# A change to a kernel

A Trainium2 kernel in raw Bass. Each change is traced through the code before it is run; then its result is given, and at the end why.

## The inputs

From the reference program:

~~~python
D_MODEL = 1024
BATCH = 1
SEQ = 256
DEPTH = 2
N_MIXERS = 3
CHUNK = 64
D_FF = 2816
LN_EPS = 1e-5
NORM_EPS = 1e-6
DN_ALPHA = (2 * DEPTH) ** 0.25
DN_BETA = (8 * DEPTH) ** -0.25
GLA_HEADS = 4
GLA_DK = D_MODEL // (2 * GLA_HEADS)
GLA_DV = D_MODEL // GLA_HEADS
GLA_KEY = GLA_HEADS * GLA_DK
GLA_VAL = GLA_HEADS * GLA_DV
GLA_RANK = 16
GLA_TAU = 16.0
GLA_SPLITS = (GLA_KEY, GLA_KEY, GLA_VAL, GLA_VAL, GLA_RANK)
RET_HEADS = 4
RET_DK = D_MODEL // RET_HEADS
RET_DV = 2 * D_MODEL // RET_HEADS
RET_KEY = RET_HEADS * RET_DK
RET_VAL = RET_HEADS * RET_DV
RET_SPLITS = (RET_KEY, RET_KEY, RET_VAL, RET_VAL)
ROPE_BASE = 10000.0
SSD_INNER = 2 * D_MODEL
SSD_HEADDIM = 64
SSD_HEADS = SSD_INNER // SSD_HEADDIM
SSD_GROUPS = 4
SSD_HPG = SSD_HEADS // SSD_GROUPS
SSD_STATE = 128
SSD_CONV = 4
SSD_CONV_DIM = SSD_INNER + 2 * SSD_GROUPS * SSD_STATE
SSD_SPLITS = (SSD_INNER, SSD_CONV_DIM, SSD_HEADS)
N_LAYERS_A = len(range(0, DEPTH, N_MIXERS))
DEPTH_2 = 1
HEAD_DIM = 64
def setup_inputs(seed=0):
    out = dict(first_inputs(seed))
    for name, value in second_inputs(seed + 1).items():
        if name != "x":
            out[name + "_2"] = value
    return out
def setup_inputs(seed=0):
    import zlib
    import numpy as np
    out = dict(_drawn_inputs(seed))
    spreads = {}
    factors = {'gla_b_gate': 5.616,
     'gla_norm_g': 8.0,
     'ret_norm_g': 24.624,
     'b_forget_2': 64.0,
     'ln1_b_2': 2.925,
     'ln2_b_2': 2.869}
    for name, (base, spread) in spreads.items():
        noise = np.random.default_rng([zlib.crc32(name.encode()), seed]).standard_normal(out[name].shape)
        drawn = base * np.exp(spread * noise) if base else spread * noise
        out[name] = __import__('jax').numpy.asarray(drawn.astype(out[name].dtype))
    for name, factor in factors.items():
        out[name] = (out[name] * factor).astype(out[name].dtype)
    return out
~~~

## The kernel

This version passes the check below. Parts that the changes do not touch are left out, as marked.

~~~python
from contextlib import ExitStack
import concourse.bass as bass
import numpy as np
from concourse import mybir
F32 = mybir.dt.float32
F32R = mybir.dt.float32r
U32 = mybir.dt.uint32
ALU = mybir.AluOpType
ACT = mybir.ActivationFunctionType
AX_X = mybir.AxisListType.X
P = 128
D = 1024
TOK = 256
TB = TOK // P
KC = D // P
# ... lines 16 to 22 left out
GLA_HEADS, GLA_DK, GLA_DV, GLA_RANK, GLA_TAU = 4, 128, 256, 16, 16.0
# ... lines 24 to 52 left out
def build(nc, io):
    ctx = ExitStack()
    with ctx:
        def sb(name, shape, dt=F32, where=ctx):
            return where.enter_context(nc.sbuf_tensor(name, shape, dt))
# ... lines 58 to 68 left out
        g_bg = sb("gla_b_gate", [P, GLA_HEADS])
# ... lines 70 to 75 left out
        x_hi, x_lo = x_both[:, :, 0, :], x_both[:, :, 1, :]
# ... lines 77 to 82 left out
        bank = ctx.enter_context(nc.psum_tensor("psum", [P, 8, NCOL], F32))
# ... lines 84 to 93 left out
        with ExitStack() as ph:
            g_qT = sb("gla_qT", [P, GLA_HEADS, TOK], F32, ph)
            g_kT = sb("gla_kT", [P, GLA_HEADS, TOK], F32, ph)
            g_v = sb("gla_v", [P, TB, D], F32, ph)
            g_r = sb("gla_r", [P, TB, D], F32, ph)
            g_z = sb("gla_z", [P, GLA_HEADS, TOK], F32, ph)
            g_t = sb("gla_t", [P, GLA_HEADS, TOK], F32, ph)
            g_cum = sb("gla_cum", [P, GLA_HEADS, TOK], F32, ph)
            g_up = sb("gla_exp_cum", [P, GLA_HEADS, TOK], F32, ph)
            g_dn = sb("gla_exp_minus_cum", [P, GLA_HEADS, TOK], F32, ph)
            g_end = sb("gla_exp_to_end", [P, GLA_HEADS, TOK], F32, ph)
            g_kend = sb("gla_k_end", [P, TB, GLA_HEADS * GLA_DK], F32, ph)
            g_s = sb("gla_scores", [P, TB, GLA_HEADS, P], F32, ph)
            g_state = sb("gla_state", [P, 3, GLA_HEADS, GLA_DV], F32, ph)
            g_tail = sb("gla_w_low", [P, KC, P], F32, ph)
            g_tail_hi = sb("gla_w_low_hi", [P, KC, P], F32R, ph)
# ... lines 110 to 116 stand in the diff
            chunk_mask = g_cst[:, TOK:TOK + GLA_HEADS * P]
        with ExitStack() as ph:
            r_qk = sb("ret_qkT", [P, 2, KC, TOK], F32, ph)
            r_v = sb("ret_v", [P, TB, 2 * D], F32, ph)
            r_g = sb("ret_g", [P, TB, 2 * D], F32, ph)
            r_rot = sb("ret_rot", [P, 2, 2, 2, TOK], F32, ph)
# ... lines 123 to 174 left out
        turned, turned_hi, operand_ready = sem("turned"), sem("turned_hi"), sem("operand_ready")
# ... lines 176 to 178 left out
        dve_step, pool_step, act_step = sem("dve_step"), sem("pool_step"), sem("act_step")
        out_stored = sem("out_stored")
        gla_loaded, ret_loaded, att_loaded = sem("gla_loaded"), sem("ret_loaded"), sem("att_loaded")
# ... lines 182 to 186 left out
        upd_ready, state_ready, gla_o = sem("upd_ready"), sem("state_ready"), sem("gla_o")
        ss_ready, gate_ready, mixed = sem("ss_ready"), sem("gate_ready"), sem("mixed")
# ... lines 189 to 191 left out
        unit_copied = sem("unit_copied")
# ... lines 193 to 205 left out
        pairs = [work[:, 0:2, :], work[:, 2:4, :]]
        quarter_pair = [pairs[0], pairs[0], pairs[1], pairs[0]]
        ret_hi = lambda c: r_hi2[:, c:c + 2, :] if c < KC else x_hi[:, c - KC:c - KC + 2, :]
        block_acc = lambda tb: acc[:, 2 * tb:2 * tb + 2, :]
# ... lines 210 to 216 left out
        order = ["ln1", "gla", "ln2", "ln3", "ln4", "ret", "ln5", "ln6", "mrg", "ln7"]
        turns, at = {"x": 0}, KC // 2
        for what in order:
            turns[what] = at
# ... lines 221 to 227 left out
        sig_of = lambda half, b: sig[3 if (half, b) == (1, 2) else b]
# ... lines 229 to 231 left out
        def _(sp):
            sp.dma_start(xn[:, 0, :], io["x"][0]).then_inc(x_loaded[0], 16)
            for n in range(RING):
                if n == 2:
                    sp.dma_start(xn[:, 1, :], io["x"][1]).then_inc(x_loaded[1], 16)
                sp.dma_start(raw[:, n, :], io["weights"][n]).then_inc(weight_loaded[n], 16)
            rounds = (N_TILES - RING) // RING
            with sp.Fori(0, rounds) as i:
                for n in range(RING, 2 * RING):
                    src = io["weights"][bass.ds(sp.snap(i * RING + n), 1)].rearrange("a p n -> (a p) n")
                    sp.wait_ge(lo_split, i * RING + (n - RING + 1))
                    sp.dma_start(raw[:, n % RING, :], src).then_inc(weight_loaded[n % RING], 16)
            for n in range(RING * (rounds + 1), N_TILES):
                sp.wait_ge(lo_split, n - RING + 1)
                sp.dma_start(raw[:, n % RING, :], io["weights"][n]).then_inc(weight_loaded[n % RING], 16)
            for tb in range(TB):
                for b in range(2):
                    cols = slice(b * NCOL, (b + 1) * NCOL)
                    sp.wait_ge(xn_ready, 4 * 7 + 2 * tb + b + 1)
                    sp.dma_start(io["out"][tb][:, cols], xn[:, tb, cols]).then_inc(out_stored, 16)
            sp.wait_ge(out_stored, 16 * 2 * TB)
        @block.gpsimd
        def _(pool):
# ... lines 255 to 260 left out
            def inverse_root(out, var, scale, eps, n):
                powers[0] += 1
                pool.wait_ge(var_ready, powers[0])
                link(nc.gpsimd.tensor_scalar(out, var, scale, eps, ALU.mult, ALU.add))
                nc.gpsimd.tensor_tensor(out, out, minus_half[:, 0:n], ALU.pow).then_inc(rstd_ready, 1)
            link(nc.gpsimd.memset(minus_half[:, :], -0.5))
            def split_lo_piece(n, ln):
                s = slot_of(n)
                pool.wait_ge(piece_hi, ln)
                nc.gpsimd.tensor_tensor(w_lo[:, s, 0:POOL_COLS], raw[:, s, 0:POOL_COLS], w_hi[:, s, 0:POOL_COLS].bitcast(F32),
                                        ALU.subtract).then_inc(piece_split, 1)
            def load_rows(ln):
                for j in range(2):
                    pool.dma_start(ln_rows[:, j, :], io["ln_rows"][2 * (ln - 1) + j:2 * (ln - 1) + j + 1, :]
                                   .to_broadcast([P, D])).then_inc(rows_loaded, 16)
            def residual(tb, alpha):
                nc.gpsimd.tensor_scalar(resid[:, tb, :], xn[:, tb, :], alpha, 0.0, ALU.mult, ALU.add).then_inc(resid_ready, 1)
            def layer_norm(ln):
                for tb in range(TB):
                    inverse_root(ln_rstd[:, tb:tb + 1], variance[:, tb:tb + 1], 1.0, LN_EPS, 1)
                    if ln < 8 and tb == 0:
                        pool.wait_ge(xn_ready, 4 * (ln - 1) + 2)
                        split_lo_piece(LAYER_STARTS[ln] + 1, ln)
                if ln < 8:
                    pool.wait_ge(xn_ready, 4 * ln)
                    for tb in range(TB):
                        residual(tb, ALPHA if ln < 6 else ALPHA_2)
                    load_rows(ln + 1)
            for tb in range(TB):
                pool.wait_ge(x_loaded[tb], 16)
                residual(tb, ALPHA)
# ... lines 292 to 310 stand in the diff
            layer_norm(4)
            for u in range(4):
                for j in range(2):
                    pool.wait_ge(rot_ready, 2 * u + j + 1)
                    head = 2 * (u % 2) + j
                    qk = r_qk[:, u // 2, 2 * head:2 * head + 2, :]
                    by_cos, by_sin = r_rot[:, j, 0], r_rot[:, j, 1]
                    nc.gpsimd.tensor_tensor(qk[:, 0, :], by_cos[:, 0, :], by_sin[:, 1, :], ALU.subtract)
                    nc.gpsimd.tensor_tensor(qk[:, 1, :], by_sin[:, 0, :], by_cos[:, 1, :], ALU.add).then_inc(rope_done, 1)
            pool.wait_ge(ret_loaded, 32)
            def head_gain(h):
                pool.wait_ge(unit_copied, 3 + h)
                for tb in range(TB):
                    cols = slice(h * RET_DV, (h + 1) * RET_DV)
                    last = nc.gpsimd.tensor_tensor(r_g[:, tb, cols], r_g[:, tb, cols], r_gain, ALU.mult)
                last.then_inc(gate_ready, 1)
# ... lines 327 to 334 left out
            for br in range(2):
                for g, (tb, heads) in enumerate(groups):
                    pool.wait_ge(weight_ready, 3 * br + g + 1)
                    for h in heads:
                        p = a_p[:, h, block_cols(tb)]
                        last = nc.gpsimd.tensor_scalar(p, p, a_sum[:, tb, h:h + 1], 0.0, ALU.mult, ALU.add)
# ... lines 341 to 344 left out
        def _(act):
# ... lines 346 to 350 left out
            def split_hi(n, i=0, first_piece=False):
# ... lines 352 to 357 left out
                if first_piece:
                    nc.scalar.activation(w_hi[:, s, 0:POOL_COLS], raw[:, s, 0:POOL_COLS], ACT.Copy).then_inc(piece_hi, 1)
                whole = slice(POOL_COLS if first_piece else 0, 2 * D)
                nc.scalar.activation(w_hi[:, s, whole], raw[:, s, whole], ACT.Copy).then_inc(hi_split, 1)
            def turn_hi(what, hi, banks, swap=0):
                for b in banks:
                    act.wait_ge(turned, turns[what] + b + 1)
                    nc.scalar.activation(hi[:, 2 * b:2 * b + 2, :], two(work[:, (b + swap) % 4, :]), ACT.Copy).then_inc(turned_hi, 1)
            def rows_hi(what, tb, banks):
                for b in range(2):
                    act.wait_ge(turned, turns[what] + 2 * tb + b + 1)
                    nc.scalar.activation(x_hi[:, 4 * b:4 * b + 4, tb * P:(tb + 1) * P],
                                         banks[:, b, :].rearrange("p (c t) -> p c t", c=4),
                                         ACT.Copy).then_inc(turned_hi, 1)
            def layer_norm(ln, end):
                for tb in range(TB):
                    act.wait_ge(mean_ready, 2 * (ln - 1) + tb + 1)
                    link(nc.scalar.activation(squares[:, :], xn[:, tb, :], ACT.Square, bias=scaled_mean[:, tb:tb + 1],
                                              scale=D ** -0.5, accum_out=variance[:, tb:tb + 1]))
                    act.sem_inc(var_ready, 1)
                    if ln == 8:
                        continue
                    if tb == 0 and ln != 2:
                        split_hi(end)
                    if tb == 0 and ln == 2:
# ... lines 383 to 385 left out
                    rows_hi(f"ln{ln}", tb, block_acc(tb))
                    if tb == 0 and ln != 2:
                        split_hi(end + 1, first_piece=True)
            def ffn(n0, f):
# ... lines 390 to 393 left out
                def hidden_hi(j, slot, src, i=0):
                    nc.scalar.activation(hid_hi[:, 2 * slot:2 * slot + 2, :], src, ACT.Copy).then_inc(hid_hi_done, 1)
# ... lines 396 to 408 left out
                def summed_step(j, i=0):
# ... lines 410 to 414 left out
                    for at, banks in halves_of(j):
                        nc.scalar.activation(gate_up[:, at:at + 2, :], against_lo(banks), ACT.Copy).then_inc(against_lo_copied, 1)
# ... lines 417 to 427 left out
            def unit(n, u, out, func=ACT.Copy, scale=1.0):
# ... lines 429 to 431 left out
                ins = nc.scalar.activation(out, src, func, scale=scale)
                ins.then_inc(pair_free[u % 2], 1)
                split_hi(n + 4)
            act.dma_start(ident, io["constants"][:, 0, :]).then_inc(ident_loaded, 16)
            rows_hi("x", 0, block_acc(0))
            split_hi(0)
            split_hi(1)
            rows_hi("x", 1, block_acc(1))
            split_hi(2)
            ffn(N_FFN0, 0)
# ... lines 442 to 448 stand in the diff
            nc.scalar.activation(g_tail_hi[:, :, :], g_tail[:, :, :], ACT.Copy).then_inc(tail_hi_done, 1)
            unit(n, 0, g_v[:, :, 0:512])
            act.wait_ge(low_ready, 1)
            nc.scalar.activation(g_low[:, :], acc[0:GLA_RANK, 0, 0:TOK], ACT.Copy).then_inc(low_copied, 1)
            flat = lambda t: t.rearrange("p h t -> p (h t)")
# ... lines 454 to 457 left out
            unit(n + 4, 2, as_pair(g_qT[:, :, :]), scale=GLA_DK ** -0.5)
            act.wait_ge(cum_ready, 1)
            nc.scalar.activation(g_up[:, :, :], g_cum[:, :, :], ACT.Exp, scale=1.0 / GLA_TAU)
            nc.scalar.activation(g_dn[:, :, :], g_cum[:, :, :], ACT.Exp, scale=-1.0 / GLA_TAU)
            nc.scalar.activation(g_end[:, :, :], g_end[:, :, :], ACT.Exp, scale=1.0 / GLA_TAU).then_inc(exp_ready, 1)
            unit(n + 6, 3, as_pair(g_kT[:, :, :]))
            split_hi(n + 11)
# ... lines 465 to 476 stand in the diff
                act.sem_inc(var_ready, 1)
            act.wait_ge(weights_used, n + 10)
            nc.scalar.activation(g_r[:, :, 0:512], pairs[0], ACT.Silu).then_inc(pair_free[0], 1)
            gate_copied(4)
            split_hi(n + 12)
            split_hi(n + 13)
            square_sums(0)
            act.wait_ge(weights_used, n + 12)
# ... lines 485 to 493 stand in the diff
            ffn(N_FFN1, 1)
            layer_norm(3, N_FFN2)
            ffn(N_FFN2, 2)
            act.dma_start(r_cst[:, :], io["ret_constants"]).then_inc(ret_loaded, 16)
            layer_norm(4, N_RET)
# ... lines 499 to 506 left out
            act.dma_start(r_gain, io["ret_gain"].to_broadcast([P, RET_DV])).then_inc(ret_loaded, 16)
# ... lines 508 to 510 left out
            def quarter_hi(h):
                for b in range(2):
                    act.wait_ge(turned, turns["ret"] + 2 * h + b + 1)
                    nc.scalar.activation(ret_hi(4 * h + 2 * b), two(quarter_pair[h][:, b, :]), ACT.Copy).then_inc(turned_hi, 1)
            for u in range(8, 12):
# ... lines 516 to 521 left out
                act.sem_inc(unit_copied, 1)
# ... lines 523 to 531 left out
            act.dma_start(a_tail[:, :, :], io["att_w_small"]).then_inc(att_loaded, 16)
            act.dma_start(a_cst[:, :, :], io["att_constants"]).then_inc(att_loaded, 16)
            act.dma_start(a_bf[:, :], io["b_forget"].to_broadcast([P, HEADS])).then_inc(att_loaded, 16)
            layer_norm(6, N_SEC)
            n = N_SEC
            def part(u, out, scale=1.0, mid=None):
                split_hi(n + 2 * u + 3)
                if mid:
                    mid()
                act.wait_ge(weights_used, n + 2 * u + 2)
                nc.scalar.activation(out, pairs[u % 2], ACT.Copy, scale=scale).then_inc(pair_free[u % 2], 1)
# ... lines 543 to 548 left out
            def copy_sums():
                act.wait_ge(cum_f, 1)
                nc.scalar.activation(a_c[:, :, :], acc[:, 1, 0:TB * HEADS].rearrange("p (t h) -> p t h", t=TB), ACT.Copy)
                nc.scalar.activation(a_cT[:, :], acc[0:HEADS, 0, 0:TOK], ACT.Copy, scale=-1.0).then_inc(cT_copied, 1)
            def softmax_exp(br, g):
                tb, heads = groups[g]
                act.wait_ge(max_ready, 3 * br + g + 1)
                for h in heads:
# ... lines 557 to 559 left out
            def pt_copy(br, heads):
                for h in heads:
                    act.wait_ge(p_turned, 8 * br + h + 1)
                    nc.scalar.activation(a_pt[:, h, :], acc[:, h % 4, 0:CAUSAL], ACT.Copy).then_inc(pt_act, 1)
            def out_hi(br):
                act.wait_ge(o_ready, br + 1)
                nc.scalar.activation(as_pair(a_oh[:, 4 * br:4 * br + 4, :]), acc[:, 0:2, :], ACT.Copy).then_inc(o_hi_done, 1)
            def stick_ln(r):
# ... lines 568 to 570 left out
                link(nc.scalar.activation(a_pt[:, rows, :], a_pt[:, rows, :], ACT.Exp, scale=-1.0))
# ... lines 572 to 576 left out
            def gate(j):
                kind, half, b = merge[j]
# ... lines 579 to 587 left out
            nc.scalar.activation(a_tail_hi[:, :, :], a_tail[:, :, :], ACT.Copy).then_inc(tail_hi_done, 1)
# ... lines 589 to 592 left out
            nc.scalar.activation(a_ki[0:rows, :], acc[0:rows, 0, 0:TOK], ACT.Copy).then_inc(small_copied, 1)
            def copy_small():
                act.wait_ge(small_turned, 1)
                nc.scalar.activation(a_wf[:, :, :], acc[:, 1, 0:64].rearrange("p (t c) -> p t c", t=TB)[:, :, 0:24],
                                     ACT.Copy).then_inc(wf_copied, 1)
# ... lines 598 to 659 left out
            turn_hi("mrg", x_hi, range(2), swap=2)
            split_hi(n + 42)
            turn_hi("mrg", x_hi, range(2, 4), swap=2)
# ... lines 663 to 668 left out
            def hidden2_hi(slot, src):
                nc.scalar.activation(hid_hi[:, 4 * slot:4 * slot + 4, :].rearrange("p (a b) t -> p a (b t)", a=2), src,
                                     ACT.Copy).then_inc(hid_hi_done, 1)
            def ff2_step(s, i=0):
# ... lines 673 to 677 left out
                for at, banks in wide_halves(s):
                    nc.scalar.activation(gate_up[:, at:at + 2, :], against_lo(banks), ACT.Copy).then_inc(against_lo_copied, 1)
# ... lines 680 to 694 left out
        def _(dve):
# ... lines 696 to 702 left out
            def split_lo(n, i=0):
# ... lines 704 to 707 left out
                nc.vector.tensor_tensor(w_lo[:, s, :], raw[:, s, :], w_hi[:, s, :].bitcast(F32),
                                        ALU.subtract).then_inc(lo_split, 1)
            def turn_lo(what, hi, lo, banks, swap=0):
                for b in banks:
                    dve.wait_ge(turned_hi, turns[what] + b + 1)
                    pair = lambda t: t[:, 2 * b:2 * b + 2, :]
                    nc.vector.tensor_tensor(pair(lo), two(work[:, (b + swap) % 4, :]), pair(hi).bitcast(F32),
                                            ALU.subtract).then_inc(operand_ready, 1)
            def rows_lo(what, tb, banks, which=(0, 1)):
                for b in which:
                    dve.wait_ge(turned_hi, turns[what] + 2 * tb + b + 1)
                    part = lambda t: t[:, 4 * b:4 * b + 4, tb * P:(tb + 1) * P]
                    nc.vector.tensor_tensor(part(x_lo), banks[:, b, :].rearrange("p (c t) -> p c t", c=4),
                                            part(x_hi).bitcast(F32), ALU.subtract).then_inc(operand_ready, 1)
            def layer_norm(ln, end, scale):
# ... lines 723 to 728 stand in the diff
                            dve.wait_ge(weights_used, end)
                        else:
                            dve.wait_ge(acc_ready, 3 * (ln - 1) + 2 * tb + b + 1)
                        evacuated = nc.vector.scalar_tensor_tensor(
                            out=xn[:, tb, cols], in0=acc[:, 2 * tb + b, :], scalar=scale, in1=resid[:, tb, cols],
                            op0=ALU.mult, op1=ALU.add, accum_out=row_sum[:, 2 * tb + b:2 * tb + b + 1])
                    link(evacuated)
                    sums = [row_sum[:, 2 * tb + b:2 * tb + b + 1] for b in range(2)]
                    nc.vector.tensor_scalar(scaled_mean[:, tb:tb + 1], sums[0], sums[1], -D ** -1.5,
                                            ALU.add, ALU.mult).then_inc(mean_ready, 1)
                    link(nc.vector.tensor_scalar(minus_mean[:, tb:tb + 1], sums[0], sums[1], -1.0 / D, ALU.add, ALU.mult))
                    halves = [slice(b * NCOL, (b + 1) * NCOL) for b in range(2)]
                    def centre(cols):
                        link(nc.vector.scalar_tensor_tensor(
                            out=resid[:, tb, cols], in0=xn[:, tb, cols], scalar=minus_mean[:, tb:tb + 1],
                            in1=ln_rows[:, 0, cols], op0=ALU.add, op1=ALU.mult))
                    def normalise(cols):
# ... lines 746 to 752 stand in the diff
                    centre(halves[0] if apart else slice(0, D))
                    if ln < 8 and tb == 1:
                        dve.wait_ge(hi_split, end + 2)
                        split_lo_rest(slice(POOL_COLS, POOL_COLS + NCOL))
                    count[0] += 1
                    dve.wait_ge(rstd_ready, count[0])
                    normalise(halves[0])
                    if ln < 8 and tb == 1:
                        dve.wait_ge(piece_split, ln)
                        split_lo_rest(slice(POOL_COLS + NCOL, TILE)).then_inc(lo_split, 1)
                    if apart:
                        centre(halves[1])
                    normalise(halves[1])
                    if ln < 8:
                        if tb == 0 and ln != 2:
                            split_lo(end)
# ... lines 769 to 775 stand in the diff
                def hidden(j, up, i=0):
                    dve.wait_ge(silu_done, i * 3 + j + 1)
                    nc.vector.tensor_tensor(hid[:, 0:2, :], silu_g[:, :, :], up, ALU.mult).then_inc(hid_done, 1)
                def hidden_lo(j, slot, src, i=0):
                    dve.wait_ge(hid_hi_done, i * 3 + j + 1)
                    nc.vector.tensor_tensor(hid_lo[:, 2 * slot:2 * slot + 2, :], src,
                                            hid_hi[:, 2 * slot:2 * slot + 2, :].bitcast(F32),
                                            ALU.subtract).then_inc(hid_ready, 1)
# ... lines 784 to 795 left out
                def summed_step(j, i=0):
# ... lines 797 to 800 left out
                    for part, (at, banks) in enumerate(halves_of(j)):
                        dve.wait_ge(against_lo_copied, i * 6 + 2 * summed_before(f, j) + part + 1)
                        nc.vector.tensor_tensor(gate_up[:, at:at + 2, :], against_hi(banks), gate_up[:, at:at + 2, :],
# ... lines 804 to 815 left out
            rows_lo("x", 0, block_acc(0))
            split_lo(0)
            split_lo(1)
            rows_lo("x", 1, block_acc(1))
# ... lines 820 to 823 left out
            def tail_lo(lo, whole, hi, count):
                dve.wait_ge(tail_hi_done, count)
                nc.vector.tensor_tensor(lo[:, :, :], whole[:, :, :], hi[:, :, :].bitcast(F32), ALU.subtract).then_inc(tail_ready, 1)
            dve.wait_ge(gla_loaded, 16 * 5)
# ... lines 828 to 833 left out
            for h in range(GLA_HEADS):
# ... lines 835 to 837 left out
            nc.vector.scalar_tensor_tensor(out=g_t[:, :, :], in0=g_z[:, :, :], scalar=-1.0, in1=g_z[:, :, :],
                                           op0=ALU.mult, op1=ALU.min).then_inc(naz_ready, 1)
            split_lo(n + 6)
            dve.wait_ge(ln1p_ready, 1)
            link(nc.vector.scalar_tensor_tensor(out=g_z[:, :, :], in0=g_z[:, :, :], scalar=0.0, in1=g_t[:, :, :],
                                                op0=ALU.min, op1=ALU.subtract))
            for h in range(GLA_HEADS):
                last = nc.vector.tensor_tensor_scan(g_cum[:, h, :], chunk_keep, g_z[:, h, :], 0.0, ALU.mult, ALU.add)
            link(last)
            cum_c = g_cum[:, :, :].rearrange("p h (c t) -> p (h c) t", t=CHUNK)
            nc.vector.tensor_tensor(g_end[:, :, :].rearrange("p h (c t) -> p (h c) t", t=CHUNK),
                                    cum_c[:, :, CHUNK - 1:CHUNK].to_broadcast([P, 16, CHUNK]), cum_c,
                                    ALU.subtract).then_inc(cum_ready, 1)
# ... lines 851 to 855 left out
            nc.vector.tensor_tensor(g_qT[:, :, :], g_qT[:, :, :], g_up[:, :, :], ALU.mult)
            nc.vector.tensor_tensor(g_end[:, :, :], g_kT[:, :, :], g_end[:, :, :], ALU.mult)
            nc.vector.tensor_tensor(g_dn[:, :, :], g_kT[:, :, :], g_dn[:, :, :], ALU.mult).then_inc(dec_ready, 1)
# ... lines 859 to 865 left out
            def state(c):
                dve.wait_ge(upd_ready, c + 1)
                src = (block_acc(1) if c == 0 else pairs[0]).rearrange("p a (b v) -> p (a b) v", b=2)
                if c == 0:
                    nc.vector.tensor_copy(g_state[:, 0], src).then_inc(state_ready, 1)
                    return
                dve.wait_ge(state_ready, c)
                for h in range(GLA_HEADS):
                    end = c * CHUNK + CHUNK - 1
                    last = nc.vector.scalar_tensor_tensor(out=g_state[:, c, h, :], in0=g_state[:, c - 1, h, :],
                                                          scalar=g_up[:, h, end:end + 1], in1=src[:, h, :],
                                                          op0=ALU.mult, op1=ALU.add)
                last.then_inc(state_ready, 1)
# ... lines 879 to 900 stand in the diff
            ffn(N_FFN1, 1)
            layer_norm(3, N_FFN2, 0.5)
            ffn(N_FFN2, 2)
            layer_norm(4, N_RET, 0.5)
            n = N_RET
# ... lines 906 to 908 left out
            for u in range(4):
# ... lines 910 to 912 left out
                for j in range(2):
# ... lines 914 to 916 left out
                    nc.vector.tensor_tensor(r_rot[:, j, 0], src, cos.rearrange("p (b t) -> p b t", b=1)
                                            .to_broadcast([P, 2, TOK]), ALU.mult)
                    last = nc.vector.tensor_tensor(r_rot[:, j, 1], src, sin.rearrange("p (b t) -> p b t", b=1)
                                                   .to_broadcast([P, 2, TOK]), ALU.mult)
# ... lines 921 to 924 left out
            for u in range(5, 8):
# ... lines 926 to 928 left out
                if u == 5:
                    for h in range(RET_HEADS):
                        dve.wait_ge(rs_ready, h + 1)
                        nc.vector.tensor_tensor(r_s[:, h, :], acc[:, h, 0:CAUSAL], decay[:, h, :],
                                                ALU.mult).then_inc(rs_decayed, 1)
# ... lines 934 to 942 left out
            def normed_output(tb):
                count[0] += 1
                dve.wait_ge(rstd_ready, count[0])
                for h in range(RET_HEADS):
                    i = 4 * tb + h
                    cols = slice(h * RET_DV, (h + 1) * RET_DV)
                    last = nc.vector.tensor_scalar(r_o[:, tb, cols], acc[:, h, :], mv[:, i, 0:1], rstd[:, i:i + 1],
                                                   ALU.subtract, ALU.mult)
# ... lines 951 to 957 stand in the diff
                for b in range(2):
                    c = 4 * h + 2 * b
                    dve.wait_ge(turned_hi, turns["ret"] + 2 * h + b + 1)
                    nc.vector.tensor_tensor(r_lo[:, c:c + 2, :], two(quarter_pair[h][:, b, :]), ret_hi(c).bitcast(F32),
                                            ALU.subtract).then_inc(operand_ready, 1)
# ... lines 963 to 991 left out
            def index_scores(p):
# ... lines 993 to 997 left out
                for b in range(2):
                    for i in range(per):
                        h = first + 2 * i + b
                        src = relu[:, p % 2, b * NCOL + i * width:b * NCOL + (i + 1) * width]
                        if h == 0:
                            link(nc.vector.tensor_scalar(score, src, a_wf[:, tb, h:h + 1], None, ALU.mult))
                        else:
                            link(nc.vector.scalar_tensor_tensor(out=score, in0=src, scalar=a_wf[:, tb, h:h + 1],
                                                                in1=score, op0=ALU.mult, op1=ALU.add))
# ... lines 1007 to 1012 left out
            def logits(br, g):
                tb, heads = groups[g]
                cols, width = block_cols(tb), TOK if tb else P
                if br == 0:
                    for h in heads:
                        last = nc.vector.scalar_tensor_tensor(
                            out=a_p[:, h, cols], in0=negdist[:, cols], scalar=2.0 ** -(h + 1), in1=a_sc[:, 0, cols],
                            op0=ALU.mult, op1=ALU.add)
                    link(last)
                dve.wait_ge(logits_ready, 3 * br + g + 1)
                for h in heads:
                    b, i = h % 2, (h - heads[0]) // 2
                    src = acc[:, 2 * ((g + br) % 2) + b, i * width:(i + 1) * width]
                    last = nc.vector.tensor_tensor_reduce(
                        out=a_p[:, h, cols], in0=src, in1=a_p[:, h, cols] if br == 0 else causal[:, cols],
                        scale=1.0, scalar=-3.4e38, op0=ALU.add, op1=ALU.max, accum_out=a_max[:, 0, tb, h:h + 1])
                link(last)
                hs = slice(heads[0], heads[-1] + 1)
                if br == 0:
                    nc.vector.tensor_scalar(a_max[:, 1, tb, hs], a_max[:, 0, tb, hs], -1.0, None, ALU.mult).then_inc(max_ready, 1)
# ... lines 1033 to 1035 left out
                nc.vector.tensor_tensor(a_max[:, 1, tb, hs], a_c[:, tb, hs], a_max[:, 0, tb, hs], ALU.subtract).then_inc(max_ready, 1)
            def inverse_sums(br, g):
                tb, heads = groups[g]
                dve.wait_ge(exp_done, 3 * br + g + 1)
                hs = slice(heads[0], heads[-1] + 1)
# ... lines 1041 to 1045 left out
            def out_lo(br):
                dve.wait_ge(o_hi_done, br + 1)
                part = lambda t: as_pair(t[:, 4 * br:4 * br + 4, :])
                nc.vector.tensor_tensor(part(a_ol), acc[:, 0:2, :], part(a_oh).bitcast(F32), ALU.subtract).then_inc(o_done, 1)
            strict4 = strict.rearrange("p (h c) -> p h c", h=1).to_broadcast([P, 4, CAUSAL])
            z = acc[:, 0:4, 0:CAUSAL]
            def stick_logs(r):
# ... lines 1053 to 1057 left out
                nc.vector.tensor_tensor(a_pt[:, rows, :], a_pt[:, rows, :], strict4, ALU.mult).then_inc(sb_l, 1)
# ... lines 1059 to 1062 left out
            def stick_mask(r):
                dve.wait_ge(sb_exp, r + 1)
                rows = slice(4 * r, 4 * r + 4)
                nc.vector.tensor_tensor(a_p[:, rows, :], a_p[:, rows, :], strict4, ALU.mult).then_inc(sb_a, 1)
            def gate_product(j):
                kind, half, b = merge[j]
                u = SEC_UNITS + j
                dve.wait_ge(weights_used, merge_tile[j] + 1)
                dve.wait_ge(sig_done, 1 + [m for m in merge if m[0] == "gate"].index(("gate", half, b)))
# ... lines 1072 to 1085 left out
            nc.vector.scalar_tensor_tensor(out=a_lf[:, 1], in0=a_lf[:, 0], scalar=-1.0, in1=a_lf[:, 0],
                                           op0=ALU.mult, op1=ALU.min).then_inc(lf_in, 1)
            split_lo(n + 6)
            dve.wait_ge(lf_ln, 1)
            nc.vector.scalar_tensor_tensor(out=a_lf[:, 2], in0=a_lf[:, 0], scalar=0.0, in1=a_lf[:, 1],
                                           op0=ALU.min, op1=ALU.subtract).then_inc(lf_ready, 1)
# ... lines 1092 to 1177 left out
            def square(j, up, i=0):
                dve.wait_ge(silu_done, i * 3 + j + 1)
                nc.vector.tensor_tensor(as_pair(hid[:, :, :]), as_pair(hid[:, :, :]), up, ALU.mult).then_inc(hid_done, 1)
            def summed_square(s, i=0):
                for part, (at, banks) in enumerate(wide_halves(s)):
                    dve.wait_ge(against_lo_copied, i * 6 + 2 * (summed_before(4, 1) + s - 1) + part + 1)
# ... lines 1184 to 1188 left out
                nc.vector.scalar_tensor_tensor(out=hid[:, :, :], in0=gate_up[:, :, :], scalar=0.0, in1=gate_up[:, :, :],
                                               op0=ALU.max, op1=ALU.mult).then_inc(hid_done, 1)
            def hidden2_lo(j, slot, src, i=0):
                dve.wait_ge(hid_hi_done, i * 3 + j + 1)
                part = lambda t: as_pair(t[:, 4 * slot:4 * slot + 4, :])
                nc.vector.tensor_tensor(part(hid_lo), src, part(hid_hi).bitcast(F32), ALU.subtract).then_inc(hid_ready, 1)
# ... lines 1195 to 1213 left out
        def _(pe):
# ... lines 1215 to 1223 left out
            def turn_rows(what, src, tb, banks, ready, value):
                def turn_bank(b):
# ... lines 1226 to 1229 left out
                    ins.then_inc(turned, 1)
# ... lines 1231 to 1233 left out
            def first_unit(n, out, what, turn_second):
                for tb in range(TB):
                    t = slice(tb * P, (tb + 1) * P)
                    for s in range(2):
                        slot = slot_of(n + s)
                        chunks = [(4 * s + k, slice(k * NCOL, (k + 1) * NCOL)) for k in range(4)]
                        def hi_by_hi():
                            pe.wait_ge(hi_split, n + s + 1)
                            pe.wait_ge(turned_hi, turns[what] + 2 * tb + s + 1)
# ... lines 1243 to 1245 left out
                        def lo_by_hi(last):
                            pe.wait_ge(operand_ready, turns[what] + 2 * tb + s + 1)
# ... lines 1248 to 1325 left out
            def down(n, h_hi, h_lo, chunks, first, final, i=0, ready=None):
                slot = slot_of(n)
                pe.wait_ge(lo_split, i + (n + 1))
                for k, c in enumerate(chunks):
                    if ready is not None:
                        pe.wait_ge(operand_ready, ready + c // 2 + 1)
# ... lines 1332 to 1364 left out
            def turn_hidden(j, cols, banks):
                pe.wait_ge(hid_done, j + 1)
                src = hid[:, :, :].rearrange("p c t -> p (c t)")
                for c in range(cols // P):
                    for tb in range(TB):
                        at = (c % 2) * TOK + tb * P
                        ins = nc.tensor.transpose(banks[:, c // 2, at:at + P], src[:, tb * cols + c * P:tb * cols + (c + 1) * P], ident)
# ... lines 1372 to 1402 left out
            for turn_bank in turn_rows("x", xn, 0, block_acc(0), x_loaded[0], lambda b: 16):
# ... lines 1404 to 1406 left out
            first_unit(N_FFN0, pairs[0], "x", turn_rows("x", xn, 1, block_acc(1), x_loaded[1], lambda b: 16))
# ... lines 1408 to 1411 left out
            for c in range(KC):
                last = three(acc[:, 0, 0:TOK], g_tail_hi[:, c, :], g_tail_lo[:, c, :], x_hi[:, c, :], x_lo[:, c, :],
                             c == 0, c == KC - 1)
            last.then_inc(low_ready, 1)
            def gate_logits():
                pe.wait_ge(low_copied, 1)
                for h in range(GLA_HEADS):
# ... lines 1419 to 1421 left out
            def chunk_scores():
                pe.wait_ge(dec_ready, 1)
                for tb in range(TB):
                    for h in range(GLA_HEADS):
                        last = nc.tensor.transpose(acc[:, 3 * tb, h * P:(h + 1) * P], g_end[:, h, tb * P:(tb + 1) * P], ident)
                    last.then_inc(kend_turned, 1)
                for tb in range(TB):
                    t = slice(tb * P, (tb + 1) * P)
                    for h in range(GLA_HEADS):
# ... lines 1431 to 1433 left out
            def update(c, out):
                rows, tb = slice((c % 2) * CHUNK, (c % 2 + 1) * CHUNK), c // 2
                for h in range(GLA_HEADS):
                    last = mm(out[:, h // 2, (h % 2) * GLA_DV:(h % 2 + 1) * GLA_DV],
                              g_kend[rows, tb, h * GLA_DK:(h + 1) * GLA_DK], g_v[rows, tb, h * GLA_DV:(h + 1) * GLA_DV],
                              start=(h % 2 == 0), stop=True, skip_group_check=True)
                last.then_inc(upd_ready, 1)
            def gla_out(tb, h):
                return acc[:, 2 * tb + h // 2, (h % 2) * GLA_DV:(h % 2 + 1) * GLA_DV]
            def within_chunks(tb):
                for h in range(GLA_HEADS):
                    mm(gla_out(tb, h), g_s[:, tb, h, :], g_v[:, tb, h * GLA_DV:(h + 1) * GLA_DV],
                       start=(h % 2 == 0), stop=False, skip_group_check=True)
            def from_state(c):
                rows, tb = slice((c % 2) * CHUNK, (c % 2 + 1) * CHUNK), c // 2
                pe.wait_ge(state_ready, c)
# ... lines 1450 to 1461 stand in the diff
                pe.wait_ge(pair_free[u % 2], u // 2)
                (features_unit if u < 4 else tokens_unit)(n + 2 * u, pairs[u % 2], between=between)
            pe.wait_ge(kend_copied, TB)
            pe.wait_ge(gs_masked, TB)
            update(0, block_acc(1))
# ... lines 1467 to 1477 stand in the diff
                         [(x_hi, x_lo, c) for c in range(4, 8)], final=2)
            normed_unit(N_FFN1, pairs[0], 2)
            ffn(N_FFN1, 1)
            normed_unit(N_FFN2, pairs[0], 3)
            ffn(N_FFN2, 2)
# ... lines 1483 to 1504 left out
            def turn_quarter(h):
                pe.wait_ge(mixed, TB + h + 1)
                for c in range(4):
# ... lines 1508 to 1511 left out
                    if c % 2:
                        ins.then_inc(turned, 1)
# ... lines 1514 to 1525 left out
            def ret_product(j):
                c = 2 * j
                at = c % KC
                down(N_RET_OUT + j, r_hi2 if c < KC else x_hi, r_lo[:, c - at:c - at + KC, :], range(at, at + 2), j == 0, False,
                     ready=turns["ret"] + (c - at) // 2)
            pe.wait_ge(operand_ready, turns["ret"] + 2)
# ... lines 1532 to 1537 left out
            pe.wait_ge(operand_ready, turns["ret"] + 4)
# ... lines 1539 to 1541 left out
            block_product(N_RET_OUT + 5, operand_ready, lambda tb, s: turns["ret"] + 6 + s,
                          [(x_hi, r_lo[:, KC:2 * KC, :], c) for c in range(2, 8)], final=5)
# ... lines 1544 to 1552 left out
            def small():
                pe.wait_ge(tail_ready, 2)
                for c in range(KC):
                    last = three(acc[:, 0, 0:TOK], a_tail_hi[:, c, :], a_tail_lo[:, c, :], x_hi[:, c, :], x_lo[:, c, :],
# ... lines 1557 to 1587 left out
            def key_sums(g):
                tb, heads = groups[g]
# ... lines 1590 to 1595 left out
            def logits(br, g):
                tb, heads = groups[g]
# ... lines 1598 to 1646 left out
            def merge_unit(j, between={}):
                kind, half, b = merge[j]
# ... lines 1649 to 1665 left out
            def turn_merged(half):
                pe.wait_ge(merged_ready, half + 1)
                for c in range(4 * half, 4 * half + 4):
# ... lines 1669 to 1671 left out
                    if c % 2:
                        ins.then_inc(turned, 1)
# ... lines 1674 to 1752 left out
def _column_tiles(w):
    return [w[r:r + 512].reshape(4, P, NCOL).transpose(1, 0, 2).reshape(P, TILE) for r in (0, 512)]
def _row_tiles(w):
    return [w[r:r + 256].reshape(2, P, D).transpose(1, 0, 2).reshape(P, TILE) for r in range(0, w.shape[0], 256)]
def _weight_stream(a):
# ... lines 1758 to 1776 left out
    gate = lambda half, b: units(w, [at["gates"] + b * D + half * NCOL])
    branch = lambda half, b: _column_tiles(np.concatenate([a["w_branch_2"][0, b][:, half * NCOL:(half + 1) * NCOL]] * 2))[:1]
# ... lines 1779 to 1790 left out
def _constants():
# ... lines 1792 to 1797 left out
    gla = np.concatenate([keep] + [same] * GLA_HEADS, 1).astype(f)
# ... lines 1799 to 1808 left out
    before = np.concatenate([i[:, None] < t[None, :], i[:, None] < i[None, :]], 1)
    att = np.stack([np.where(gap >= 0, 0.0, NEG), -gap, before], 1).astype(f)
    return square, gla, ret, att
def kernel(**inputs):
# ... lines 1813 to 1816 left out
    square, gla, ret, att = _constants()
    gains = [a["ln_g"][i, j] for i in range(2) for j in range(3)] + [a["ln1_g_2"][0], a["ln2_g_2"][0]]
    shifts = [a["ln_b"][i, j] for i in range(2) for j in range(3)] + [a["ln1_b_2"][0], a["ln2_b_2"][0]]
    by_chunk = lambda w: w.reshape(KC, P, -1).transpose(1, 0, 2)
    arrays = {
        "weights": weights,
        "x": a["x"][0].reshape(TB, P, D),
        "constants": square,
        "ln_rows": np.stack([r for g, b in zip(gains, shifts) for r in (g, b)]),
        "gla_w_low": by_chunk(np.concatenate([a["gla_w_in"][0][:, 3 * D:]] * (P // GLA_RANK), 1)),
# ... lines 1827 to 1833 stand in the diff
        "att_constants": att,
        "b_forget": a["b_forget_2"],
    }
    nc = _bacc.Bacc("TRN2", target_bir_lowering=False, num_devices=1)
    io, data = {}, {}
    for name, v in arrays.items():
        data[f"in_{name}"] = np.ascontiguousarray(v)
        io[name] = nc.dram_tensor(f"in_{name}", v.shape, F32, kind="ExternalInput").ap()
    io["out"] = nc.dram_tensor("out_0", (TB, P, D), F32, kind="ExternalOutput").ap()
    build(nc, io)
    r = _run(nc, [data], core_ids=[0])
    return r.results[0]["out_0"].reshape(1, TOK, D)
~~~

## The check

Each version is built for the chip and then run in the instruction-level simulator with its race detector on. The run must end, and the outputs must be finite and agree with the reference within bounds. A version can fail by a data race, a semaphore race, a deadlock, NaN or inf, wrong values, a read of memory that it has not written, or a refusal by the build. The simulator fills memory that was never written with NaN and refuses most reads of bytes that still belong to an earlier tile.

## Change 1, to the kernel above

~~~diff
--- before.py
+++ after.py
@@ -110,7 +110,7 @@
             g_tail_lo = sb("gla_w_low_lo", [P, KC, P], F32R, ph)
             g_low = sb("gla_low", [GLA_RANK, TOK], F32, ph)
             g_wg = sb("gla_w_gate", [GLA_RANK, GLA_HEADS * GLA_DK], F32, ph)
-            g_gain = sb("gla_gain", [P, GLA_DV], F32, ph)
+            g_gain = sb("gla_gain", [P, 2], F32, ph)
             g_cst = sb("gla_constants", [P, TOK + GLA_HEADS * P], F32, ph)
             g_junk = sb("gla_junk", [P, GLA_DV], F32, ph)
             chunk_keep = g_cst[:, 0:TOK]
@@ -292,19 +292,7 @@
             load_rows(1)
             pool.dma_start(cst[:, 1:, :], io["constants"][:, 1:, :]).then_inc(consts_loaded, 16)
             layer_norm(1)
-            pool.wait_ge(gla_loaded, 16 * 5)
-            def gate_gain(tb, heads):
-                for h in heads:
-                    cols = slice(h * GLA_DV, (h + 1) * GLA_DV)
-                    last = nc.gpsimd.tensor_tensor(g_r[:, tb, cols], g_r[:, tb, cols], g_gain[:, :], ALU.mult)
-                last.then_inc(gate_ready, 1)
-            pool.wait_ge(unit_copied, 1)
-            for tb in range(TB):
-                gate_gain(tb, (0, 1))
             inverse_root(rstd[:, 0:4], g_ss[:, 0:4], 1.0 / GLA_DV, NORM_EPS, 4)
-            pool.wait_ge(unit_copied, 2)
-            for tb in range(TB):
-                gate_gain(tb, (2, 3))
             inverse_root(rstd[:, 4:8], g_ss[:, 4:8], 1.0 / GLA_DV, NORM_EPS, 4)
             layer_norm(2)
             layer_norm(3)
@@ -442,7 +430,7 @@
             for dst, name in ((g_tail, "gla_w_low"), (g_wg, "gla_w_gate"), (g_bg, "gla_b_gate"),
                               (g_cst, "gla_constants")):
                 act.dma_start(dst[tuple([slice(None)] * len(dst.shape))], io[name]).then_inc(gla_loaded, 16)
-            act.dma_start(g_gain[:, :], io["gla_gain"].to_broadcast([P, GLA_DV])).then_inc(gla_loaded, 16)
+            act.dma_start(g_gain[:, :], io["gla_gain"]).then_inc(gla_loaded, 16)
             layer_norm(1, N_GLA)
             n = N_GLA
             act.wait_ge(gla_loaded, 16 * 5)
@@ -465,12 +453,20 @@
             for tb in range(TB):
                 act.wait_ge(kend_turned, tb + 1)
                 nc.scalar.activation(g_kend[:, tb, :], acc[:, 3 * tb, :], ACT.Copy).then_inc(kend_copied, 1)
+            def gained_hi(tb, banks):
+                for b in range(2):
+                    act.wait_ge(turned, turns["gla"] + 2 * tb + b + 1)
+                    for half in range(2):
+                        last = nc.scalar.activation(x_hi[:, 4 * b + half:4 * b + 4:2, tb * P:(tb + 1) * P],
+                                                    banks[:, b, :].rearrange("p (c t) -> p c t", c=4)[:, half::2, :],
+                                                    ACT.Copy, scale=g_gain[:, half:half + 1])
+                    last.then_inc(turned_hi, 1)
             def gate_copied(u):
                 act.wait_ge(pair_free[u % 2], u // 2 + 1)
                 act.sem_inc(unit_copied, 1)
             def square_sums(tb):
-                act.wait_ge(gla_o, tb + 1)
                 for h in range(GLA_HEADS):
+                    act.wait_ge(gla_o, GLA_HEADS * tb + h + 1)
                     src = acc[:, 2 * tb + h // 2, (h % 2) * GLA_DV:(h % 2 + 1) * GLA_DV]
                     link(nc.scalar.activation(g_junk[:, :], src, ACT.Square,
                                               accum_out=g_ss[:, 4 * tb + h:4 * tb + h + 1]))
@@ -485,9 +481,9 @@
             nc.scalar.activation(g_r[:, :, 512:1024], pairs[1], ACT.Silu).then_inc(pair_free[1], 1)
             gate_copied(5)
             split_hi(n + 14)
-            rows_hi("gla", 0, pairs[1])
+            gained_hi(0, pairs[1])
             square_sums(1)
-            rows_hi("gla", 1, pairs[0])
+            gained_hi(1, pairs[0])
             for j in range(2):
                 split_hi(N_GLA_OUT + j + 3)
             layer_norm(2, N_FFN1)
@@ -723,6 +719,7 @@
                 dve.wait_ge(rows_loaded, 32 * ln)
                 for tb in range(TB):
                     dve.wait_ge(resid_ready, 2 * (ln - 1) + tb + 1)
+                    held = ln == 2
                     for b in range(2):
                         cols = slice(b * NCOL, (b + 1) * NCOL)
                         if (tb, b) == (1, 1):
@@ -746,7 +743,9 @@
                         nc.vector.scalar_tensor_tensor(
                             out=xn[:, tb, cols], in0=resid[:, tb, cols], scalar=ln_rstd[:, tb:tb + 1],
                             in1=ln_rows[:, 1, cols], op0=ALU.mult, op1=ALU.add).then_inc(xn_ready, 1)
-                    apart = tb == 1
+                    if held and tb == 1:
+                        rows_lo("ln2", 0, block_acc(0), (1,))
+                    apart = ln < 8 and tb == 1
                     def split_lo_rest(cols):
                         s = slot_of(end + 1)
                         return nc.vector.tensor_tensor(w_lo[:, s, cols], raw[:, s, cols], w_hi[:, s, cols].bitcast(F32), ALU.subtract)
@@ -769,7 +768,8 @@
                         rows_lo(f"ln{ln}", tb, block_acc(tb), (0,))
                         if tb == 1:
                             split_lo(end + 2)
-                        rows_lo(f"ln{ln}", tb, block_acc(tb), (1,))
+                        if not held or tb == 1:
+                            rows_lo(f"ln{ln}", tb, block_acc(tb), (1,))
             count = [0]
             def ffn(n0, f):
                 j0 = f * FFN_STEPS
@@ -879,22 +879,31 @@
             def gated_output(tb):
                 count[0] += 1
                 dve.wait_ge(rstd_ready, count[0])
-                dve.wait_ge(gate_ready, TB + tb + 1)
+                dve.wait_ge(unit_copied, 2)
                 for h in range(GLA_HEADS):
                     cols = slice(h * GLA_DV, (h + 1) * GLA_DV)
                     last = nc.vector.scalar_tensor_tensor(
                         out=g_v[:, tb, cols], in0=acc[:, 2 * tb + h // 2, (h % 2) * GLA_DV:(h % 2 + 1) * GLA_DV],
                         scalar=rstd[:, 4 * tb + h:4 * tb + h + 1], in1=g_r[:, tb, cols], op0=ALU.mult, op1=ALU.mult)
                 last.then_inc(mixed, 1)
+            def gained_lo(tb, banks):
+                for b in range(2):
+                    dve.wait_ge(turned_hi, turns["gla"] + 2 * tb + b + 1)
+                    for half in range(2):
+                        part = lambda t: t[:, 4 * b + half:4 * b + 4:2, tb * P:(tb + 1) * P]
+                        last = nc.vector.scalar_tensor_tensor(
+                            out=part(x_lo), in0=banks[:, b, :].rearrange("p (c t) -> p c t", c=4)[:, half::2, :],
+                            scalar=g_gain[:, half:half + 1], in1=part(x_hi).bitcast(F32), op0=ALU.mult, op1=ALU.subtract)
+                    last.then_inc(operand_ready, 1)
             state(0)
             split_lo(n + 13)
             state(1)
             gated_output(0)
             state(2)
-            rows_lo("gla", 0, pairs[1])
+            gained_lo(0, pairs[1])
             split_lo(n + 14)
             gated_output(1)
-            rows_lo("gla", 1, pairs[0])
+            gained_lo(1, pairs[0])
             for j in range(2):
                 split_lo(N_GLA_OUT + j + 3)
             layer_norm(2, N_FFN1, 1.0)
@@ -951,7 +960,7 @@
                 link(last)
                 dve.sem_inc(ret_normed, 1)
             def gated_head(h):
-                dve.wait_ge(gate_ready, 2 * TB + h + 1)
+                dve.wait_ge(gate_ready, h + 1)
                 cols = slice(h * RET_DV, (h + 1) * RET_DV)
                 nc.vector.tensor_tensor(r_o[:, :, cols], r_o[:, :, cols], r_g[:, :, cols], ALU.mult).then_inc(mixed, 1)
             def quarter_lo(h):
@@ -1450,12 +1459,13 @@
                 for h in range(GLA_HEADS):
                     last = mm(gla_out(tb, h)[rows], g_qT[:, h, c * CHUNK:(c + 1) * CHUNK], g_state[:, c - 1, h, :],
                               start=False, stop=True, skip_group_check=True)
-                return last
+                    if c % 2:
+                        last.then_inc(gla_o, 1)
             def second_chunk():
                 pe.wait_ge(state_ready, 1)
                 pe.wait_ge(pair_free[0], 3)
                 update(1, pairs[0])
-                from_state(1).then_inc(gla_o, 1)
+                from_state(1)
                 within_chunks(1)
             tokens_unit(n + 2, pairs[1], between={4: gate_logits})
             for u, between in ((2, {}), (3, {}), (4, {4: chunk_scores})):
@@ -1467,11 +1477,12 @@
             within_chunks(0)
             pe.wait_ge(pair_free[1], 2)
             tokens_unit(n + 10, pairs[1], between={4: second_chunk})
+            pe.wait_ge(state_ready, 2)
+            update(2, pairs[0])
             from_state(2)
-            update(2, pairs[0])
             for turn_bank in turn_rows("gla", g_v, 0, pairs[1], mixed, lambda b: 1):
                 turn_bank()
-            from_state(3).then_inc(gla_o, 1)
+            from_state(3)
             block_product(N_GLA_OUT, operand_ready, lambda tb, s: turns["gla"] + 2 * tb + 1, [(x_hi, x_lo, c) for c in range(4)],
                          first=True, between=turn_rows("gla", g_v, 1, pairs[0], mixed, lambda b: 2))
             block_product(N_GLA_OUT + 2, operand_ready, lambda tb, s: turns["gla"] + 2 * tb + 2,
@@ -1827,7 +1838,7 @@
         "gla_w_gate": a["gla_w_gate"][0],
         "gla_b_gate": a["gla_b_gate"][0].reshape(GLA_HEADS, P).T,
         "gla_constants": gla,
-        "gla_gain": a["gla_norm_g"],
+        "gla_gain": a["gla_norm_g"][0].reshape(2, P).T,
         "ret_constants": ret,
         "ret_gain": a["ret_norm_g"],
         "att_w_small": by_chunk(small),
~~~

### Trace

1. The diff, hunk by hunk.
- `g_gain` shrinks from [P, 256] to [P, 2].
- Pool: the `gla_loaded` wait, `gate_gain`, two `unit_copied` waits and four `gate_ready` increments are removed.
- ACT: the `g_gain` DMA loses its broadcast.
- ACT: new `gained_hi` (reads `pairs[...]` and `g_gain`, writes `x_hi`, increments `turned_hi`); `square_sums` waits on `gla_o` per head.
- ACT: `rows_hi("gla")` becomes `gained_hi`.
- DVE `layer_norm`: `held = ln == 2`; `rows_lo("ln2", 0, block_acc(0), (1,))` moves into the tb 1 trip; `apart` becomes false for ln 8.
- DVE: `gated_output` waits on `unit_copied >= 2`; new `gained_lo`.
- DVE: `gated_head` waits on `gate_ready >= h + 1`.
- PE: `from_state` increments `gla_o` per head for odd c; `update(2)` moves ahead of `from_state(2)` behind `state_ready >= 2`.
- Host: `gla_gain` becomes `reshape(2, P).T`.

2. Shapes and values of the gain. `gla_norm_g[0]` has GLA_DV = 256 elements, as the old `[P, GLA_DV]` broadcast shows, so `g_gain[p, half] = gain[128*half + p]`. After the transpose, chunk c holds features 128c + p, and the position within a head is (c % 2)*128 + p. For b = 0, half 0 the slice `0:4:2` is chunks 0, 2; half 1 gives `1:4:2`, chunks 1, 3. For b = 1 they are 4, 6 and 5, 7. The source `[:, half::2, :]` picks the same two chunks of the bank. The gain lands on the right feature, and `gained_lo` forms src*gain − hi, the matching low part. The host array is made contiguous, so the DMA moves 128 rows of 8 bytes; it still adds 16 to `gla_loaded`, which totals 80.

3. Who writes `g_gain` before its reads? The DMA does. ACT has `act.wait_ge(gla_loaded, 16 * 5)` and DVE has `dve.wait_ge(gla_loaded, 16 * 5)`, both ahead of the new functions. A [P, 1] fp32 SBUF pointer is a legal scale on ScalarE and a legal scalar on VectorE; `gained_lo` has one PSUM tensor input and one SBUF input. Both reads are covered.

4. `gate_ready` counts. Before, GLA gave 4 increments and `gated_head(h)` waited for 4 + h + 1. Now only `head_gain` increments it, once per head, so values 1 to 4 meet `h + 1` for h = 0 to 3. `unit_copied` still gets 2 from `gate_copied(4)` and `gate_copied(5)`, so `head_gain`'s `3 + h` is unchanged. The counts agree.

5. Does `gated_output` still see finished `g_r`? `gate_copied(5)` waits for `pair_free[1] >= 3`, which the second Silu raises on completion, then increments `unit_copied` to 2; `gate_copied(4)` did likewise for the first Silu. `dve.wait_ge(unit_copied, 2)` therefore follows both writes. For deadlock: the second Silu needs `weights_used >= n + 12`, from `tokens_unit(n + 10)`, whose `second_chunk` needs only `state_ready >= 1`. Old `gate_ready >= 3` needed the same `unit_copied >= 2`, so no new cycle forms.

6. Waits lost on Pool. The two `inverse_root` calls keep their own `var_ready` wait, and `g_ss` is written under `link` before `act.sem_inc(var_ready, 1)`. Pool no longer touches `g_r` or `g_gain`, so the removed waits guarded nothing that remains.

7. `turned_hi` and `operand_ready` counts. Each new function increments once per b, on the last of two instructions, as `rows_hi` and `rows_lo` did: values `turns["gla"]` + 1 to 4. `gained_lo` waits for `turned_hi` of the same b before reading that bank, so ACT and DVE do not share the bank at once. The two halves write disjoint chunks.

8. PE reorder. `update(2, pairs[0])` overwrites `pairs[0]`, which `state(1)` reads. `pe.wait_ge(state_ready, 2)` now stands directly before it, and `state(1)` raises `state_ready` to 2 on its last instruction. `upd_ready` still runs 1, 2, 3. Closed by that wait.

9. The held `rows_lo`. For ln 2 the order of `operand_ready` increments stays (0,0), (0,1), (1,0), (1,1), since the moved call comes before tb 1's `rows_lo`. It reads `acc[:, 1, :]` after `turned_hi >= turns["ln2"] + 2`; tb 1's evacuation reads banks 2 and 3. PE's later use of that bank is left out. With `apart` false for ln 8, `centre(slice(0, D))` covers all columns under `link` before both `normalise` calls, so `xn_ready` gets the same two increments.

10. `gla_o` by hand. `gla_out(tb, h)` is `acc[:, 2 * tb + h // 2, (h % 2) * 256 : ...]`. In `from_state(1)`: tb 0, `rows` = 64:128. Head 0 writes acc bank 0, columns 0:256, and raises `gla_o` to 1. Head 1 writes acc bank 0, columns 256:512, `gla_o` 2. Heads 2 and 3 write bank 1, values 3 and 4. `from_state(3)` does the same on banks 2 and 3 with values 5 to 8. The waits `4 * tb + h + 1` match these totals, so no hang arises.

11. Is the ACT read of head 0 kept apart from the PE write of head 1? `square_sums(0)`, h = 0, waits only for `gla_o >= 1`, then reads `acc[:, 0, 0:256]` on all 128 partitions. The next matmul, head 1, writes the same bank on partitions 64 to 127, quadrants 2 and 3, and carries no wait on ACT; the only wait in `from_state(1)` was `state_ready >= 1`. The Trainium skill, "PSUM — Partial Sum Buffer", states that two engines on one bank and quadrant collide even at disjoint columns, and that guards must go by bank and quadrant rather than by address. Nothing orders this read against this write. The old code waited for the increment on head 3's matmul, which covered both banks.

12. Could another ACT wait close it? Ahead of `square_sums(0)` stand `weights_used >= n + 10`, `gate_copied(4)`, `split_hi(n + 12)` and `split_hi(n + 13)`. `second_chunk` itself waits for `pair_free[0] >= 3`, raised by the first Silu, so that wait precedes `from_state(1)`. The wait `weights_used >= n + 12`, which would follow `second_chunk`, comes after `square_sums(0)`. The waits inside `split_hi` are left out. For tb 1, `gained_hi(0, pairs[1])` waits for `turns["gla"] + 2`, raised by transposes that PE issues before `from_state(3)`, so head 0's read of bank 2 at `gla_o >= 5` is likewise unordered with head 1's write. Heads 2 and 3 repeat the pattern on banks 1 and 3.

13. Weighing. Values, counts, the gain load and the reordered update all close on printed lines. The one open fault is the per-head `gla_o` wait: ScalarE reads half a PSUM bank while TensorE may be writing the other half, with no semaphore between them, on all four acc banks. The data read would be complete, so the failure is the bank conflict itself rather than wrong numbers. The forecast is a data race, first met at `square_sums(0)`, h = 0, against head 1's matmul in `from_state(1)`, and otherwise at `square_sums(1)`.

Verdict before the run: it fails with a data race (chance of passing: 14 in 100).

### Result

The version failed with a data race.

~~~text
PsumBankConflict: PSUM bank conflict (core 0): Activation READ(psum) and the earlier PE WRITE(psum) both use PSUM bank 0, partitions 64-95, and nothing orders them: the earlier instruction is PE instruction #1441 and engine Activation is only synchronized with PE instructions through #1440.
Prior Instruction I-5079 :  PE Matmult out=[dt.float32@psum_set+262400:[[4096, 64], [1, 256]]] in=[dt.float32@gla_state_set+256:[[3072, 128], [1, 256]], dt.float32@gla_qT_set+320:[[1024, 128], [1, 64]]] start_tensor_calc=False stop_tensor_calc=True tile_size=(128, 64) tile_position=(0, 64)  update:S[gla_o]++1
Current Instruction I-603 : ACT Activation wait:S[gla_o]>=1 out=[dt.float32@gla_junk_set:[[256, 128], [1, 256]], dt.float32@gla_sumsq_set:[[8, 128], [1, 1]]] in=[dt.float32@psum_set:[[4096, 128], [1, 256]], 0, 1, 0] func=ActivationFunctionType.Square  update:S[act_step]++1
~~~

## Trying a fix

Step 11 found it: Activation I-603 waits `gla_o>=1`, head 0's increment, matmul #1440; I-5079, matmul #1441, is head 1's write at column 256 of bank 0, reported on partitions 64-95. Each read needs its bank's second increment; the same line serves all four banks.

~~~diff
--- before.py
+++ after.py
@@ -467,5 +467,5 @@
             def square_sums(tb):
                 for h in range(GLA_HEADS):
-                    act.wait_ge(gla_o, GLA_HEADS * tb + h + 1)
+                    act.wait_ge(gla_o, GLA_HEADS * tb + 2 * (h // 2) + 2)
                     src = acc[:, 2 * tb + h // 2, (h % 2) * GLA_DV:(h % 2 + 1) * GLA_DV]
                     link(nc.scalar.activation(g_junk[:, :], src, ACT.Square,
~~~

The waits become 2, 2, 4, 4 and 6, 6, 8, 8, so ScalarE reads a bank only after both of its heads are written, while the other bank may still be in work. The totals 4 and 8 are reached by the existing increments, and no new instruction or space is added. The remaining risk is a second fault hidden behind the first, most likely around the held `rows_lo` of ln2 or the left-out waits. Chance of passing: 88 in 100.

The patched version passed the check.

The pass confirms the new waits: each `Square` now follows both head writes of its bank, and the total of 8 increments still suffices. This cures the fault, though the patched version was not run on a chip. Reads still start bank by bank; only the start after a bank's first head is given up. `from_state` could be mended too, raising `gla_o` only after odd heads, with the waits renumbered. No hidden second fault showed.

## Why change 1 failed

The rule is in the Trainium skill, "PSUM — Partial Sum Buffer": two engines on one bank and quadrant collide even at disjoint columns. The original kernel had the same read and write, protected by `from_state(1).then_inc(gla_o, 1)` on head 3's matmul. The page says that a chip raises `PSUM_COLLISION` and colliding reads mostly return wrong data, so a chip would be harmed whenever the two overlap (not run).

The trace in hindsight. The forecast was right, and step 11 decided it. One statement was false: step 5 says that `second_chunk` needs only `state_ready >= 1`, but it also has `pe.wait_ge(pair_free[0], 3)`, as step 12 says; the first Silu raises that count ahead of `square_sums(0)`, so the finding of no deadlock stands. Step 13's "rather than wrong numbers" holds for the check alone, since on a chip a colliding read mostly returns wrong data. Step 12 left the waits inside `split_hi` open as left-out lines; the message settles that they do not order the reported pair. Step 9 rested on PE's left-out later use of that bank; the patched version keeps the held `rows_lo` and passes, so the check accepts it. The repeats on banks 1, 2 and 3 (step 12) are the same fault, not reported by a run, and the patched version removes them.

To carry over. When a wait on matmul results is made finer, map each increment to the PSUM bank it covers and check that every later matmul that writes a bank and quadrant which the released reader touches, even at other columns, waits until that read is done.
